# A change to a kernel

A Trainium2 kernel in raw Bass. Each change is traced through the code before it is run; then its result is given, and at the end why.

## The inputs

From the reference program:

~~~python
D_MODEL = 1024
BATCH = 1
SEQ = 256
DEPTH = 1
MIX_WIDTH = D_MODEL
ATT_HEADS = 8
ATT_HEAD_DIM = 64
ATT_W = ATT_HEADS * ATT_HEAD_DIM
ROPE_DIM = ATT_HEAD_DIM // 4
ROPE_THETA = 500000.0
MOBA_BLOCK = 256
MOBA_TOPK = 3
Q_BLOCK = 64
MLSTM_HEADS = 4
MLSTM_QK_DIM = 64
MLSTM_V_DIM = 128
ML_QK_W = MLSTM_HEADS * MLSTM_QK_DIM
ML_V_W = MLSTM_HEADS * MLSTM_V_DIM
MLSTM_CHUNK = 64
D_FF = 4 * D_MODEL
EPS = 1e-6
IN_SPLITS = (ATT_W, ATT_W, ATT_W, ML_QK_W, ML_QK_W, ML_V_W, ML_V_W, MLSTM_HEADS, MLSTM_HEADS)
IN_WIDTH = 3 * ATT_W + 2 * ML_QK_W + 2 * ML_V_W + 2 * MLSTM_HEADS
DEPTH_2 = 2
ATTN_HEADS = 4
HEAD_DIM = 64
ATTN_W = ATTN_HEADS * 2 * HEAD_DIM
ROT_DIM = HEAD_DIM // 4
Q_BLOCK_2 = 128
CONV_W = 512
CONV_K = 31
D_FF_2 = ((int(math.ceil(8 * D_MODEL / 3)) + 255) // 256) * 256
N_BRANCH = 2
Q_OFF = 0
K_OFF = Q_OFF + ATTN_W
V_OFF = K_OFF + ATTN_W
C_OFF = V_OFF + ATTN_W
G_OFF = C_OFF + 2 * CONV_W
N_IN = G_OFF + N_BRANCH * D_MODEL
N_MOD = 6
def setup_inputs(seed=0):
    out = dict(first_inputs(seed))
    for name, value in second_inputs(seed + 1).items():
        if name != "x":
            out[name + "_2"] = value
    return out
def setup_inputs(seed=0):
    import zlib
    import numpy as np
    out = dict(_drawn_inputs(seed))
    spreads = {}
    factors = {'b_igate': 28.357,
     'g_mlstm_out': 3.505,
     'g_mix_post': 3.405,
     'g_mlp_pre': 4.018,
     'g_mlp_post': 4.231,
     'ada_b_2': 3.423,
     'norm1_g_2': 8.0,
     'lambda_q1_2': 6.925,
     'lambda_k1_2': 5.012,
     'subln_g_2': 38.71,
     'dw_conv_b_2': 25.402,
     'conv_ln_g_2': 45.947,
     'conv_ln_b_2': 43.769,
     'norm2_g_2': 8.0,
     'final_g_2': 32.152,
     'lambda_q2_2': 2.698}
    for name, (base, spread) in spreads.items():
        noise = np.random.default_rng([zlib.crc32(name.encode()), seed]).standard_normal(out[name].shape)
        drawn = base * np.exp(spread * noise) if base else spread * noise
        out[name] = __import__('jax').numpy.asarray(drawn.astype(out[name].dtype))
    for name, factor in factors.items():
        out[name] = (out[name] * factor).astype(out[name].dtype)
    return out
~~~

## The kernel

This version passes the check below. Parts that the changes do not touch are left out, as marked.

~~~python
from contextlib import ExitStack
import numpy as np
import concourse.bass as bass
from concourse import mybir
F32 = mybir.dt.float32
F32R = mybir.dt.float32r
I32 = mybir.dt.int32
ALU = mybir.AluOpType
ACT = mybir.ActivationFunctionType
AX = mybir.AxisListType
P = 128
S = 256
TT = S // P
D = 1024
KD = D // P
GF = 512
GT = GF // P
CK = 4
RING = 3
LEAD = 2
EPS = 1e-6
EPS_SUB = 1e-5
QK = 64
# ... lines 24 to 35 stand in the diff
MODS = 48
ADA_W = D
ADA_T = ADA_W // P
ADA_GROUPS = MODS // ADA_T
ADA_RING = 3
ADA_P = KD
# ... lines 42 to 46 left out
C_ID, C_ROT, C_ONE = 0, P, 2 * P
C_ADD, C_MUL, C_FREQ = 3 * P, 6 * P, 9 * P
C_ALL = 9 * P + 1
def constants():
# ... lines 51 to 53 left out
    half = QK // 8
    freq = 500000.0 ** (-np.arange(0, 2 * half, 2, dtype=np.float32) / np.float32(2 * half))
    for p in range(P):
        d = p % QK
        if d < half:
            c[p + half, C_ROT + p] = -1.0
        elif d < 2 * half:
            c[p - half, C_ROT + p] = 1.0
        if d < 2 * half:
            c[p, C_FREQ] = freq[d % half]
# ... lines 64 to 67 left out
    up = (i[:, None] <= i[None, :]).astype(np.float32)
# ... lines 69 to 80 left out
class Own:
    def __init__(self, eng, sem, steps):
        self.eng, self.sem, self.steps, self.n, self.last = eng, sem, steps, Tally(), None
    def __call__(self, ins, name=None, value=None):
        name = name or self.steps
        ins.then_inc(self.sem(name), 1)
        self.last = name, value or self.n(name)
        return self.last[1]
    def settle(self):
        self.eng.wait_ge(self.sem(self.last[0]), self.last[1])
def plan(t):
    chunks, groups = [], {}
    def group(name, w, cols, tiles, start=0):
        _, ids = groups.setdefault(name, (len(groups), []))
        for k in range(start, tiles, CK):
            nk = min(CK, tiles - k)
# ... lines 97 to 128 left out
def two_blocks(nc, t, consts, out):
    chunks, groups = plan(t)
# ... lines 131 to 152 left out
    for name, ap, tiles in srcs:
# ... lines 154 to 157 left out
    for c, (nk, parts) in enumerate(chunks):
        count[c % RING] += 16 * len(parts)
        landed.append(count[c % RING])
    with ExitStack() as ctx:
# ... lines 162 to 166 left out
        def sem(name):
            if name not in sems:
                sems[name] = nc.alloc_semaphore(name)
            return sems[name]
        mm = ps("mm", [P, 4, GF])
        pa = ps("pa", [P, GF])
# ... lines 173 to 180 left out
        act_hi = sb("act_hi", [P, KD, S], F32R)
        act_lo = sb("act_lo", [P, KD, S], F32R)
        hf = sb("hf", [P, 4, S])
        sq = sb("sq", [P, KD, S])
# ... lines 185 to 245 left out
        last = ExitStack()
# ... lines 247 to 253 left out
        ones = cst[:, C_ONE:C_ONE + P]
        def pcols(name):
            at, _, tiles = pack[name]
# ... lines 257 to 262 left out
        def freed(name):
            g = groups[name][0]
            return f"group_free{g % 2}", g // 2 + 1
# ... lines 266 to 270 left out
        def out_chunks(l):
            return sorted(groups[(l, "out", 0)][1] + groups[(l, "out", 1)][1])
        block = ctx.enter_context(nc.Block())
        @block.sync
        def _(sp):
            sp.dma_start(cst[:, 0:C_ADD], consts[:, 0:C_ADD]).then_inc(sem("squares_loaded"), 16)
            for half in range(2):
                f = slice(half * D // 2, (half + 1) * D // 2)
                for tt in range(TT):
                    sp.dma_start(xin[:, tt, f], t["x"][0, tt * P:tt * P + P, f]).then_inc(sem(f"x_loaded{half}"), 16)
# ... lines 281 to 283 left out
            for c, (nk, parts) in enumerate(chunks):
                while j < pieces and ada_pos[j] + 3 == c:
# ... lines 286 to 288 left out
                    src = t["ada_w_2"][i // ADA_GROUPS, k * P:(k + 1) * P, i % ADA_GROUPS * ADA_W:(i % ADA_GROUPS + 1) * ADA_W]
                    sp.dma_start(ada_raw[:, j % ADA_RING, :], src).then_inc(sem(f"ada_loaded{j % ADA_RING}"), 16)
                    j += 1
                if c >= RING:
                    sp.wait_ge(sem("lo_done"), c - RING + 1)
                if c == 2:
                    sp.dma_start(cst[:, C_ADD:], consts[:, C_ADD:]).then_inc(sem("const_loaded"), 16)
                for at, w, src in parts:
                    sp.dma_start(raw[:, c % RING, 0:nk, at:at + w], src).then_inc(sem(f"raw_loaded{c % RING}"), 16)
            for i in range(4):
                kh, tt = i // TT, i % TT
                sp.wait_ge(sem(f"out_ready{kh}"), tt + 1)
                f = slice(kh * GF, kh * GF + GF)
# ... lines 302 to 304 left out
        def _(pe):
            n = Tally()
            def bank(i):
                used = n.seen(f"bank{i}")
                n(f"bank{i}")
                if used:
                    pe.wait_ge(sem(f"bank{i}_free"), used)
                return pa if i == "a" else pv[i]
            def full(ins, i):
# ... lines 314 to 325 stand in the diff
            def chunk(name, j, a_hi, a_lo, token_major=False, ready=None, per=1):
                g, ids = groups[name]
                c = ids[j]
                nk = chunks[c][0]
                if j == 0 and g >= 2:
                    pe.wait_ge(sem(f"group_free{g % 2}"), g // 2)
                pe.wait_ge(sem("lo_done"), c + 1)
                w_hi, w_lo = hi[:, c % RING], lo[:, c % RING]
# ... lines 334 to 339 stand in the diff
                    if token_major:
                        for tt in range(TT):
                            tok = slice(tt * P, tt * P + P)
                            for i, (a, w) in enumerate(((a_hi, w_hi), (a_lo, w_hi), (a_hi, w_lo))):
                                ins = pe.matmul(mm[:, b0 + tt, :], a[:, k, tok], w[:, kk, :], start=(k == 0 and i == 0),
                                                stop=(ends and i == 2), skip_group_check=True)
# ... lines 346 to 356 stand in the diff
                    i = l * ADA_GROUPS + q
                    pe.wait_ge(sem("ada_used"), (i + 1) * ADA_P)
                    b = bank(2)
                    for f in range(ADA_T):
                        ins = pe.matmul(b[:, f:f + 1], ada_acc[:, i % 2, f * P:(f + 1) * P], ones[:, 0:1], start=(f == 0), stop=True,
                                        skip_group_check=True)
                    full(ins, 2)
            def product(name, a_hi, a_lo, **kw):
                for j in range(len(groups[name][1])):
                    chunk(name, j, a_hi, a_lo, **kw)
            def sum_squares():
                bank("a")
                for pair in range(KD // 2):
# ... lines 370 to 375 stand in the diff
                for _ in range(WARM):
                    pe.matmul(pv[1][:, 0:S], ident, cst[:, C_ID:C_ID + S], start=True, stop=True)
            def rope(qk, names="qk"):
                for name in names:
                    for j in range(2):
                        i = 2 * j
                        k = (0 if name == "q" else 4) + 2 * j
                        full(pe.matmul(bank(i)[:], rot, qk[:, k:k + 2, :], start=True, stop=True), i)
            def scores(qk, u):
                b = bank(0)
                r = slice(QK * (u % 2), QK * (u % 2) + QK)
# ... lines 387 to 390 left out
            def turn(p):
                wait("probs_ready")
                b = bank(1)
# ... lines 394 to 397 left out
            def apply_v(pt, v, f0, width, r0, last):
                pe.wait_ge(sem("bank1_free"), turned.pop(0))
                b = bank(2) if r0 == 0 else pv[2]
# ... lines 401 to 403 left out
                if last:
                    full(ins, 2)
            def head_squares():
                wait("hsq_ready")
                full(pe.matmul(bank("a")[:, 0:S], ones, sq[:, 0, :], start=True, stop=True), "a")
            pe.wait_ge(sem("squares_loaded"), 16)
            for j in range(4):
# ... lines 411 to 413 left out
                b = bank(i)
                for a, k in enumerate((2 * j, 2 * j + 1)):
# ... lines 416 to 418 left out
            sum_squares()
            pe.wait_ge(sem("params_loaded"), 16 * (1 + len(srcs[::2])))
            pe.wait_ge(sem("more_params_loaded"), 16 * len(srcs[1::2]))
            b = bank(0)
            pe.transpose(b[:, 0:NROW], rows[0:NROW, :], ident[0:NROW, 0:NROW])
# ... lines 424 to 430 stand in the diff
                ins = pe.transpose(b[:, 32 * i:32 * i + TAPS], cwr[0:TAPS, i // GT, (i % GT) * P:(i % GT + 1) * P], ident[0:TAPS, 0:TAPS])
            full(ins, 2)
            chunk(("in", 1), 0, act_hi, act_lo)
            pe.wait_ge(sem(freed(("in", 0))[0]), freed(("in", 0))[1])
            rope(qk1, "q")
            chunk(("in", 1), 1, act_hi, act_lo)
            pe.wait_ge(sem(freed(("in", 1))[0]), freed(("in", 1))[1])
            rope(qk1, "k")
            chunk(("in", 2), 0, act_hi, act_lo, token_major=True)
            wait("lam_ready")
            full(pe.matmul(bank(2)[:, 0:LAYERS], ones[0:1, :], lams[0:1, 8:8 + LAYERS], start=True, stop=True), 2)
# ... lines 442 to 444 left out
            b = bank(2)
            for k in range(KD):
                ins = pe.matmul(b[0:F0 + MH, 0:S], wg[:, k, :], hng[:, k, :], start=(k == 0), stop=(k == KD - 1))
            full(ins, 2)
            for i in range(UNITS + 1):
                if i < len(todoA):
                    name, j = todoA[i]
                    chunk(name, j, act_hi, act_lo, token_major=name in (("in", 2), ("in", 4)))
# ... lines 453 to 457 left out
                if u == 0:
                    pe.wait_ge(sem(freed(("in", 2))[0]), freed(("in", 2))[1])
# ... lines 460 to 466 left out
            for g in (3, 4):
                pe.wait_ge(sem(freed(("in", g))[0]), freed(("in", g))[1])
            def m_scores(h):
                full(pe.matmul(bank(1)[:], ident[0:4, h:h + 1].to_broadcast([4, P]), gate[:, 2:4, :], start=True, stop=True), 1)
                b = bank(0)
                r = slice(QK * (h % 2), QK * (h % 2) + QK)
# ... lines 473 to 475 left out
            def m_sums(h):
                wait("mweights_ready")
                b = bank(2)
                w = pA[:, h % 2, :]
                f = slice(h * P, (h + 1) * P)
                pe.matmul(b[:, 0:S], mv[:, 0, f], w[:, 0:S], start=True, stop=False, skip_group_check=True)
                pe.matmul(b[:, P:S], mv[:, 1, f], w[:, S:3 * P], start=False, stop=True, skip_group_check=True)
                pe.matmul(b[:, S:2 * S], ones, w[:, 0:S], start=False, stop=False, skip_group_check=True)
                full(pe.matmul(b[:, S + P:2 * S], ones, w[:, S:3 * P], start=False, stop=True, skip_group_check=True), 2)
            m_scores(0)
            for h in range(MH + 1):
# ... lines 487 to 489 left out
                    m_sums(h)
                if h in fill_at:
                    chunk(("out", fill_at[h]), 0, att_hi, att_lo, ready=None if fill_at[h] else "act_ready")
                if h:
# ... lines 494 to 511 stand in the diff
                pe.wait_ge(sem(freed((l, "in", 0))[0]), freed((l, "in", 0))[1])
                rope(qk2, "q")
                chunk((l, "in", 1), 1, act_hi, act_lo)
                chunk((l, "in", 2), 0, act_hi, act_lo, token_major=True)
                pe.wait_ge(sem(freed((l, "in", 1))[0]), freed((l, "in", 1))[1])
                rope(qk2, "k")
                chunk((l, "in", 2), 1, act_hi, act_lo, token_major=True)
                wait("rope_done", 4)
                scores(qk2, 0)
                for i in range(UNITS + 2):
                    if i == CONV_END + 2:
                        wait("csq_ready")
                        b = bank("a")
                        for k in range(GT):
                            ins = pe.matmul(b[:, 0:S], ones, csq[:, k, :], start=(k == 0), stop=(k == GT - 1))
                        full(ins, "a")
                    if i < UNITS:
                        chunk(*todoB(l)[i], act_hi, act_lo)
                    else:
                        chunk((l, "conv", i - UNITS), 0, uc_hi, uc_lo, ready="uc_ready" if i == UNITS else None)
                    if i + 1 < UNITS:
                        scores(qk2, i + 1)
                    if i == CONV_END + 1:
                        wait("conv_done", GT)
                        b = bank(2)
                        for k in range(GT):
                            ins = pe.matmul(b[:, 0:S], ones, cacc[:, k, :], start=(k == 0), stop=(k == GT - 1))
                        full(ins, 2)
                    if i % 2 == 0 and i >= 2:
                        if i == 2:
                            pe.wait_ge(sem(freed((l, "in", 2))[0]), freed((l, "in", 2))[1])
                        apply_v(ptB, v2, (i // 2 - 1) * P, P, 0, True)
                    if i % 2 == 1 and i < UNITS:
                        turn(pB[:, 1, :])
                    if i % 2 == 1 and i >= 3:
                        head_squares()
                product((l, "attn", 0), o_hi, o_lo, ready="o_ready")
                product((l, "attn", 1), o_hi, o_lo)
# ... lines 550 to 563 stand in the diff
                for tt in range(TT):
                    b = bank(to[tt])
                    for k in range(GT):
                        ins = pe.transpose(b[:, k * P:(k + 1) * P], outf[:, GT * kh + k, tt * P:tt * P + P], ident)
                    full(ins, to[tt])
            last_product = (LAYERS - 1, "down", 1)
            for j in range(len(groups[last_product][1])):
                chunk(last_product, j, u_hi, u_lo)
# ... lines 572 to 580 stand in the diff
            full(ins, "a")
            turn_output(1, (1, "a"))
        @block.scalar
        def _(act):
            a = Own(act, sem, "act_step")
            n = Tally()
            def wait(name, by=1):
                act.wait_ge(sem(name), n(name, by))
            def full(i):
                wait(f"bank{i}_full")
                return pa if i == "a" else pv[i]
            def split(c):
                if c >= NCH:
                    return
                act.wait_ge(sem(f"raw_loaded{c % RING}"), landed[c])
                if c >= RING:
                    act.wait_ge(sem("mm_done"), c - RING + 1)
                nk = chunks[c][0]
                a(act.activation(hi[:, c % RING, 0:nk, :], raw[:, c % RING, 0:nk, :], ACT.Copy), "hi_done")
            def steps(name):
                for c in groups[name][1]:
                    split(c + LEAD)
            def complete(name):
                act.wait_ge(sem("mm_done"), groups[name][1][-1] + 1)
                return banks(name)
            def evacuate(name, dst, func=ACT.Copy, scale=1.0):
                a(act.activation(dst, complete(name), func, scale=scale), *freed(name))
            loaded = [None]
            def log_tables():
                if loaded[0] != "log":
                    act.preload_act_table_set("natural_log_exp_and_others")
                loaded[0] = "log"
# ... lines 613 to 615 left out
            def rstd_from(width, eps, slot, n=S):
                log_tables()
                b = full("a")
                a(act.activation(rstd[:, slot, 0:n], b[:, 0:n], ACT.Ln, scale=1.0 / width, bias=small[:, eps:eps + 1]), "banka_free")
                a.settle()
                a(act.activation(rstd[:, slot, 0:n], rstd[:, slot, 0:n], ACT.Exp, scale=-0.5), "rstd_ready")
            def squares_of_x(ready="x_ready"):
                log_tables()
                for pair in range(KD // 2):
# ... lines 625 to 635 stand in the diff
            def exps(u, s, p):
                wait("max_ready")
                i = u % 2
                for q, (lo_, hi_) in enumerate(((0, P), (P, 3 * P))):
                    a(act.activation(p[:, i, lo_:hi_], s[:, i, lo_:hi_], ACT.Exp, scale=-1.0, bias=small[:, 2 + 2 * i + q:3 + 2 * i + q],
# ... lines 641 to 643 left out
            for r, ap, tiles in list(pack.values())[::2]:
                act.dma_start(rows[r:r + tiles, :], ap.rearrange("(r p) -> r p", p=P)).then_inc(sem("params_loaded"), 16)
# ... lines 646 to 648 left out
            squares_of_x("x_tiles_ready")
# ... lines 650 to 658 left out
            steps(("in", 0))
            evacuate(("in", 0), qk1[:, 0:4, :])
            split(groups[("in", 1)][1][0] + LEAD)
            wait("angles_ready")
            a(act.activation(tabs[:, :, :], tabs[:, :, :], other(ACT.Sin)), "tables_ready")
            split(groups[("in", 1)][1][1] + LEAD)
# ... lines 665 to 713 left out
            def post_norm(stage):
                log_tables()
                src = complete((stage, 0))
                for b in range(2):
                    a(act.activation(sq[:, 2 * b:2 * b + 2, :], src[:, b, :].rearrange("p (a s) -> p a s", a=2), ACT.Square), "sq_ready")
                wait("half_done")
                src = banks((stage, 1))
                for b in range(2):
                    if b:
                        complete((stage, 1))
                    a(act.activation(sq[:, 4 + 2 * b:6 + 2 * b, :], src[:, b, :].rearrange("p (a s) -> p a s", a=2), ACT.Square), "sq_ready")
                rstd_from(D, 0, 0)
            for c in groups[("out", 0)][1][1:] + groups[("out", 1)][1][1:]:
                split(c + LEAD)
            post_norm("out")
            squares_of_x()
            rstd_from(D, 0, 1)
            high_of_norm(lambda k: hf[:, k % 4, :])
            for g in range(8):
                steps(("up", g))
                if g:
                    act.wait_ge(sem("u_ready"), g)
                a(act.activation(sq[:, 0:4, :], complete(("up", g)), ACT.Relu), *freed(("up", g)))
                a.settle()
                a(act.activation(sq[:, 4:8, :], sq[:, 0:4, :], ACT.Square))
                a.settle()
                a(act.activation(u_hi[:, 4 * g:4 * g + 4, :], sq[:, 4:8, :], ACT.Copy), "u_hi_ready")
            steps(("down", 0))
# ... lines 742 to 748 stand in the diff
                evacuate((l, "in", 3), cu[:, :, TAPS - 1:])
                steps((l, "in", 4))
                evacuate((l, "in", 4), csq[:, :, :], other(ACT.Tanh), 0.5)
                for g in (0, 1):
                    steps((l, "in", g))
                    evacuate((l, "in", g), qk2[:, 4 * g:4 * g + 4, :])
                steps((l, "in", 2))
                evacuate((l, "in", 2), v2[:, :, :])
                exps(0, sB, pB)
                for i in range(UNITS + 2):
                    if i < UNITS:
                        name, j = todoB(l)[i]
                        split(groups[name][1][j] + LEAD)
                    else:
                        split(groups[(l, "conv", i - UNITS)][1][0] + LEAD)
                    if i + 1 < UNITS:
                        exps(i + 1, sB, pB)
                    if i == CONV_END + 1:
                        wait("centred")
                        a(act.activation(csq[:, :, :], cacc[:, :, :], ACT.Square), "csq_ready")
                    if i % 2 == 0 and i >= 2:
                        wait("o_f32_ready")
                        a(act.activation(sq[:, 0, :], oB[:], ACT.Square), "hsq_ready")
                    if i == CONV_END + 2:
                        rstd_from(GF, 1, 1)
                        for k in range(GT + 1):
                            if k < GT:
                                wait("ln_ready")
                                silu_at = a(act.activation(csq[:, k, :], cacc[:, k, :], other(ACT.Silu), bias=pcols(("lnb", l))[:, k:k + 1]), "uc_f32_ready")
                            if k:
                                act.wait_ge(sem("uc_f32_ready"), silu_at - (k < GT))
# ... lines 780 to 785 left out
                    if i < UNITS and j == 1:
                        g = name[2] - 5
                        evacuate(name, gates[:, 4 * g:4 * g + 4, :], other(ACT.Tanh), 0.5)
                        log_tables()
                    if i % 2 == 1 and i >= 3:
                        high(hf[:, h % 2, :], o_hi[:, h, :], "on_ready", "o_hi_ready")
                for half in range(2):
                    steps((l, "attn", half))
                    for pair in (2 * half, 2 * half + 1):
                        k = slice(2 * pair, 2 * pair + 2)
# ... lines 796 to 802 stand in the diff
                    steps((l, "ffn", g))
                    a(act.activation(sq[:, 0:2, :], complete((l, "ffn", g))[:, 0, :], other(ACT.Silu)), "silu_gate_ready")
# ... lines 805 to 811 stand in the diff
                a(act.activation(outt[:, tt, GF:], full(i)[:], ACT.Copy, scale=rstd[:, 1, tt:tt + 1]), "out_ready1")
        @block.gpsimd
        def _(pool):
            p = Own(pool, sem, "pool_step")
            for r, ap, tiles in list(pack.values())[1::2]:
                pool.dma_start(rows[r:r + tiles, :], ap.rearrange("(r p) -> r p", p=P)).then_inc(sem("more_params_loaded"), 16)
            pairs = lamr[:].rearrange("o (l c) i d -> o l c i d", c=2)
            for i, name in enumerate(("lambda_q1_2", "lambda_k1_2", "lambda_q2_2", "lambda_k2_2")):
# ... lines 820 to 822 left out
            p.settle()
            for r, col, bias in ((0, 3072, "b_igate"), (F0, 3072 + MH, "b_fgate")):
                pool.dma_start(wg[:, :, r:r + MH], t["w_in"][0, :, col:col + MH].rearrange("(k p) f -> p k f", p=P)).then_inc(sem("gate_weights_loaded"), 16)
                pool.dma_start(gbias[r:r + MH, :], t[bias].rearrange("o h -> h o")).then_inc(sem("gate_weights_loaded"), 16)
        @block.vector
        def _(dve):
            v = Own(dve, sem, "dve_step")
            n = Tally()
            def wait(name, by=1):
                dve.wait_ge(sem(name), n(name, by))
            def full(i):
                wait(f"bank{i}_full")
                return pv[i]
            def link(ins, name=None, value=None):
                v(ins, name, value)
                v.settle()
            def split(c):
# ... lines 840 to 842 left out
                nk = chunks[c][0]
# ... lines 844 to 851 left out
            def ada_piece(j):
# ... lines 853 to 859 left out
                else:
                    link(dve.scalar_tensor_tensor(out=acc, in0=w, scalar=ca[:, 1, k:k + 1], in1=acc, op0=ALU.mult, op1=ALU.add), "ada_used")
            def advance(c):
                split(c + LEAD)
                ada_columns(c - 1)
                for j in range(pieces):
                    if ada_pos[j] == c:
                        ada_piece(j)
            def steps(name):
                for c in groups[name][1]:
                    advance(c)
            def complete(name):
                dve.wait_ge(sem("mm_done"), groups[name][1][-1] + 1)
                return banks(name)
            def low(src, d_hi, d_lo, hi_done, done, scale=None, shift=None):
                wait(hi_done)
                h = d_hi.bitcast(F32)
                if scale is not None:
                    ins = dve.scalar_tensor_tensor(out=d_lo, in0=src, scalar=scale, in1=h, op0=ALU.mult, op1=ALU.subtract)
                elif shift is not None:
                    ins = dve.scalar_tensor_tensor(out=d_lo, in0=src, scalar=shift, in1=h, op0=ALU.add, op1=ALU.subtract)
                else:
                    ins = dve.tensor_tensor(d_lo, src, h, ALU.subtract)
                v(ins, done)
# ... lines 884 to 890 stand in the diff
                        v.settle()
                    v(dve.scalar_tensor_tensor(out=dst(k), in0=x[:, k, :], scalar=gain[:, k:k + 1], in1=rstd[:, slot, :],
                                               op0=ALU.mult, op1=ALU.mult), "hf_ready")
                    if k >= 2:
                        low_part(k - 2)
                low_part(KD - 2)
                low_part(KD - 1)
                v.settle()
            def conv_work(l):
                for j in range(TAPS):
                    for k in range(GT):
                        w = convw[:, GT * l + k, j:j + 1]
                        src = cu[:, k, j:j + S]
                        name = "conv_done" if j == TAPS - 1 else f"conv_step{k}"
                        if j == 0:
                            v(dve.tensor_scalar(cacc[:, k, :], src, w, pcols(("convb", l))[:, k:k + 1], ALU.mult, ALU.add), name)
                        else:
                            dve.wait_ge(sem(f"conv_step{k}"), v.n.seen(f"conv_step{k}"))
                            v(dve.scalar_tensor_tensor(out=cacc[:, k, :], in0=src, scalar=w, in1=cacc[:, k, :], op0=ALU.mult, op1=ALU.add), name)
                        yield
            def softmax_max(u, s):
                b = full(0)
                i = u % 2
                for q, (lo_, hi_) in enumerate(((0, P), (P, 3 * P))):
                    v(dve.tensor_tensor_reduce(out=s[:, i, lo_:hi_], in0=b[:, lo_:hi_], in1=cst[:, C_ADD + lo_:C_ADD + hi_], scale=-SCALE,
                                               scalar=FAR, op0=ALU.add, op1=ALU.min, accum_out=small[:, 2 + 2 * i + q:3 + 2 * i + q]),
                      "bank0_free" if q else None)
                v.settle()
                dve.sem_inc(sem("max_ready"), 1)
            def rope(qk, blk, names="qk"):
                for j in [j for j in range(4) if "qqkk"[j] in names]:
# ... lines 922 to 924 left out
                    k = slice(2 * j, 2 * j + 2)
                    sn = tabs[:, blk, 0:S].unsqueeze(1).to_broadcast([P, 2, S])
                    cs = tabs[:, blk, S:2 * S].unsqueeze(1).to_broadcast([P, 2, S])
                    v(dve.tensor_tensor(z, b[:].rearrange("p (a s) -> p a s", a=2), sn, ALU.mult), f"bank{i}_free")
                    link(dve.tensor_tensor(qk[:, k, :], qk[:, k, :], cs, ALU.mult))
                    link(dve.tensor_tensor(qk[:, k, :], qk[:, k, :], z, ALU.add), "rope_done")
            def reduce_angles(i, ang):
                tmp, r = hf[:, 0, :], hf[:, 1, :]
                link(dve.tensor_scalar(tmp, ang, 1.0 / (2.0 * np.pi), MAGIC, ALU.mult, ALU.add))
                link(dve.tensor_scalar(tmp, tmp, MAGIC, None, ALU.subtract))
                link(dve.scalar_tensor_tensor(out=r, in0=tmp, scalar=-TWO_PI[0], in1=ang, op0=ALU.mult, op1=ALU.add))
                link(dve.scalar_tensor_tensor(out=r, in0=tmp, scalar=-TWO_PI[1], in1=r, op0=ALU.mult, op1=ALU.add))
                link(dve.scalar_tensor_tensor(out=r, in0=tmp, scalar=-TWO_PI[2], in1=r, op0=ALU.mult, op1=ALU.add))
                link(dve.tensor_scalar(tabs[:, i, 0:S], r, BEFORE_PI, -BEFORE_PI, ALU.min, ALU.max))
                link(dve.scalar_tensor_tensor(out=r, in0=tabs[:, i, 0:S], scalar=-1.0, in1=tabs[:, i, 0:S], op0=ALU.mult, op1=ALU.max))
                link(dve.tensor_scalar(tabs[:, i, S:2 * S], r, -1.0, PI / 2, ALU.mult, ALU.add), "angles_ready" if i else None)
            v(dve.memset(small[:, 0:1], EPS))
            v(dve.memset(small[:, 1:2], EPS_SUB), "eps_ready")
            for j in range(4):
                i = 2 * (j % 2)
                b = full(i)
# ... lines 946 to 951 stand in the diff
            v(dve.tensor_copy(parT[:], b[:, 0:NROW]))
            link(dve.tensor_copy(adabT[:], b[:, P:P + NMOD]), "bank0_free")
            dve.sem_inc(sem("c_loaded"), 1)
            split(0)
# ... lines 956 to 958 left out
            link(dve.tensor_scalar(ca[:, 0, :], ca[:, 0, :], 1.0, None, ALU.add))
# ... lines 960 to 963 left out
            v(dve.tensor_reduce(lams[0:1, 0:4], lamp[0:1, :, :], AX.X, ALU.add), "lam_dots_ready")
# ... lines 965 to 967 left out
            steps(("in", 0))
            v(dve.tensor_scalar(convw[:], full(2)[:, 0:32 * LAYERS * GT].rearrange("p (i j) -> p i j", j=32)[:, :, 0:TAPS], 0.5, None, ALU.mult), "bank2_free")
# ... lines 970 to 972 left out
            link(dve.tensor_scalar(lams[0:1, 8:9], lams[0:1, 8:9], -LAMBDA_INIT[0], None, ALU.add))
            v(dve.tensor_scalar(lams[0:1, 9:10], lams[0:1, 9:10], -LAMBDA_INIT[1], None, ALU.add), "lam_ready")
# ... lines 975 to 979 left out
            advance(groups[("in", 1)][1][0])
# ... lines 981 to 1052 left out
            def m_final(h):
# ... lines 1054 to 1057 left out
                dve.wait_ge(sem(freed(("in", 5))[0]), freed(("in", 5))[1])
                v(dve.scalar_tensor_tensor(out=hf[:, i, :], in0=mo[:, h, :], scalar=1.0, in1=hf[:, 2 + i, :], op0=ALU.add, op1=ALU.mult), "of_ready", MH + h + 1)
                low(hf[:, i, :], act_hi[:, 4 + h, :], act_lo[:, 4 + h, :], "act_hi_ready", "act_ready")
                v.settle()
            m_args(0)
            m_weights(0)
            for h in range(MH + 1):
                if h in fill_at:
                    split(groups[("out", fill_at[h])][1][0] + LEAD)
                if h + 1 < MH:
                    m_args(h + 1)
                    m_weights(h + 1)
                if h < MH:
# ... lines 1071 to 1079 stand in the diff
                    for a in range(2):
                        k = 2 * pair + a
                        f = k % GT
                        ins = dve.scalar_tensor_tensor(out=hf[:, f, :], in0=tile_of(src, f), scalar=gain[:, k:k + 1], in1=rstd[:, 0, :],
                                                       op0=ALU.mult, op1=ALU.mult)
                        v(ins, *(freed(name) if f == GT - 1 else ()))
                    v.settle()
                    k, f = slice(2 * pair, 2 * pair + 2), slice(2 * (pair % 2), 2 * (pair % 2) + 2)
                    link(dve.tensor_tensor(x[:, k, :], x[:, k, :], hf[:, f, :], ALU.add), "x_ready")
            for c in groups[("out", 0)][1][1:] + groups[("out", 1)][1][1:]:
                advance(c)
            post_norm("out", pcols("g_mix_post"))
            normalise(pcols("g_mlp_pre"), 1, lambda k: hf[:, k % 4, :])
            for g in range(8):
                steps(("up", g))
                k = slice(4 * g, 4 * g + 4)
                low(sq[:, 4:8, :], u_hi[:, k, :], u_lo[:, k, :], "u_hi_ready", "u_ready")
                v.settle()
            steps(("down", 0))
            steps(("down", 1))
            post_norm("down", pcols("g_mlp_post"))
            def update(name, half, gain):
                src = banks(name)
# ... lines 1103 to 1115 stand in the diff
                mod = [modT[:, l * MODS + i * KD:l * MODS + (i + 1) * KD] for i in range(6)]
                gain1, gate1, gain2, gate2 = (cols[:, 8 * i:8 * i + 8] for i in range(4))
                v(dve.scalar_tensor_tensor(out=gain1, in0=mod[1], scalar=1.0, in1=pcols(("norm1", l)), op0=ALU.add, op1=ALU.mult))
                link(dve.tensor_scalar(gate1, mod[2], 1.0, None, ALU.add))
                normalise(gain1, 1, lambda k: hf[:, k % 4, :], shift=mod[0])
                steps((l, "in", 3))
                steps((l, "in", 4))
                link(dve.memset(cu[:, :, 0:TAPS - 1], 0.0))
                name, value = freed((l, "in", 4))
                dve.wait_ge(sem(name), value)
                u = cu[:, :, TAPS - 1:]
                link(dve.scalar_tensor_tensor(out=u, in0=csq[:], scalar=1.0, in1=u, op0=ALU.add, op1=ALU.mult))
                conv = conv_work(l)
                def taps(count):
                    for _ in range(count):
                        next(conv, None)
                for c, before, name, after in zip(sum((groups[(l, "in", g)][1] for g in range(3)), []), TAPS_BEFORE, ROPE_AT, TAPS_AFTER):
# ... lines 1133 to 1138 left out
                def low_of_head(h):
                    low(hf[:, h % 2, :], o_hi[:, h, :], o_lo[:, h, :], "o_hi_ready", "o_ready")
                    v.settle()
                def gate_branch(branch, half):
                    at = (8 if branch == "conv" else 0) + 4 * half
                    g = gates[:, at:at + 4, :]
                    link(dve.scalar_tensor_tensor(out=g, in0=g, scalar=1.0, in1=complete((l, branch, half)).rearrange("p b (a s) -> p (b a) s", a=2),
                                                  op0=ALU.add, op1=ALU.mult), *freed((l, branch, half)))
                for i in range(UNITS + 2):
# ... lines 1148 to 1178 left out
                    if i <= CONV_END:
                        taps(TAPS_PER_UNIT)
                    if i == CONV_END + 2:
                        wait("rstd_ready")
                        for k in range(GT):
                            v(dve.scalar_tensor_tensor(out=cacc[:, k, :], in0=cacc[:, k, :], scalar=pcols(("lng", l))[:, k:k + 1], in1=rstd[:, 1, :],
                                                       op0=ALU.mult, op1=ALU.mult), "ln_ready")
                        for k in range(GT):
                            low(csq[:, k, :], uc_hi[:, k, :], uc_lo[:, k, :], "uc_hi_ready", "uc_ready")
                        v.settle()
# ... lines 1189 to 1198 left out
                for half in range(2):
                    steps((l, "attn", half))
                    gate_branch("attn", half)
                    pairs = [slice(2 * pair, 2 * pair + 2) for pair in (2 * half, 2 * half + 1)]
                    for k in pairs:
# ... lines 1204 to 1213 stand in the diff
                    steps((l, "ffn", g))
                    src = complete((l, "ffn", g))
                    wait("silu_gate_ready")
                    link(dve.tensor_tensor(sq[:, 4:6, :], sq[:, 0:2, :], src[:, 1, :].rearrange("p (a s) -> p a s", a=2), ALU.mult), *freed((l, "ffn", g)))
                    dve.sem_inc(sem("u_f32_ready"), 1)
                    k = slice(2 * g, 2 * g + 2)
                    low(sq[:, 4:6, :], u_hi[:, k, :], u_lo[:, k, :], "u_hi_ready", "u_ready")
# ... lines 1221 to 1228 stand in the diff
            wait("rstd_ready")
            for tt in range(TT):
                v(dve.tensor_scalar(outt[:, tt, 0:GF], full(2 * tt)[:], rstd[:, 1, tt:tt + 1], None, ALU.mult), "out_ready0")
_INS = ["x", "positions", "g_mix_pre", "w_in", "b_igate", "b_fgate", "g_mlstm_out", "w_out", "g_mix_post", "g_mlp_pre",
        "w_up", "w_down", "g_mlp_post", "c_2", "positions_2", "ada_w_2", "ada_b_2", "norm1_g_2", "w_in_2",
# ... lines 1234 to 1254 left out
~~~

## The check

Each version is built for the chip and then run in the instruction-level simulator with its race detector on. The run must end, and the outputs must be finite and agree with the reference within bounds. A version can fail by a data race, a semaphore race, a deadlock, NaN or inf, wrong values, a read of memory that it has not written, or a refusal by the build. The simulator fills memory that was never written with NaN and refuses most reads of bytes that still belong to an earlier tile. The race detector takes semaphore waits and drains, with what follows from them, as order. Queue order serves between TensorE's matmuls and transposes, except in the row-tile case below; on another engine it does not order a compute instruction's write after an earlier compute instruction's read, whatever the distance. It also counts as data races, when nothing orders them, two engines on one PSUM bank and 32-partition quadrant, reads included; two matmuls from different row tiles of one tiling mode into one bank and quadrant; and two Pool instructions in which different Q7 cores both read or both write the same 16 partitions, the cores being counted from each operand's start partition. A wait on an engine's compute instruction covers its earlier compute instructions. Most reads of SBUF or PSUM bytes last written under another tensor's name are refused, padding included.

## Change 1, to the kernel above

~~~diff
--- before.py
+++ after.py
@@ -24,12 +24,12 @@
 SCALE = QK ** -0.5
 ATTN_HEADS = 4
 FAR = 3e38
-TAPS_BEFORE, ROPE_AT, TAPS_AFTER = (13, 13, 9, 12, 7, 12), ("", "", "q", "", "k", ""), (0, 0, 2, 0, 2, 0)
-TAPS_PER_UNIT = 9
+TAPS_BEFORE, ROPE_AT, TAPS_AFTER = (13, 13, 9, 8, 0, 8), ("", "", "q", "", "k", ""), (0, 0, 2, 0, 2, 0)
+TAPS_PER_UNIT = 12
 CONV_END = 5
 UNITS = 8
 TAPS = 31
-WARM = 6
+WARM = 4
 MH = 4
 F0 = 32
 LAYERS = 2
@@ -314,12 +314,13 @@
                 ins.then_inc(sem(f"bank{i}_full"), 1)
             def wait(name, by=1):
                 pe.wait_ge(sem(name), n(name, by))
-            def tile_products(b0, slot, kk, k, tiles, a_hi, a_lo, ends):
+            def tile_products(b0, slot, kk, k, tiles, a_hi, a_lo, ends, which=range(3)):
                 w_hi, w_lo = hi[:, slot], lo[:, slot]
                 for f in tiles:
                     o = mm[:, b0 + f // 2, (f % 2) * S:(f % 2) * S + S]
                     fs = slice(f * P, f * P + P)
-                    for i, (w, a) in enumerate(((w_hi, a_hi), (w_hi, a_lo), (w_lo, a_hi))):
+                    for i in which:
+                        w, a = ((w_hi, a_hi), (w_lo, a_hi), (w_hi, a_lo))[i]
                         ins = pe.matmul(o, w[:, kk, fs], a[:, k, :], start=(k == 0 and i == 0 and f % 2 == 0),
                                         stop=(ends and i == 2), skip_group_check=True)
                 return ins
@@ -334,6 +335,12 @@
                 b0 = 2 * (g % 2)
                 for kk in range(nk):
                     k = CK * j + kk
+                    if ready == "norm_ready":
+                        wait("norm_hi_ready")
+                        tile_products(b0, c % RING, kk, k, range(GT), a_hi, a_lo, False, (0, 1))
+                        wait("norm_ready")
+                        ins = tile_products(b0, c % RING, kk, k, range(GT), a_hi, a_lo, j == len(ids) - 1 and kk == nk - 1, (2,))
+                        continue
                     if ready and k % per == 0:
                         wait(ready)
                     ends = j == len(ids) - 1 and kk == nk - 1
@@ -346,11 +353,11 @@
                     elif not (name in ahead_of_norm and j == len(ids) - 1):
                         ins = tile_products(b0, c % RING, kk, k, range(GT), a_hi, a_lo, ends)
                 if name in ahead_of_norm and j == len(ids) - 1:
-                    for pair in range(2):
+                    for tiles, done in (((0, 1), "half_done"), ((2,), "most_done"), ((3,), None)):
                         for kk in range(nk):
-                            ins = tile_products(b0, c % RING, kk, CK * j + kk, (2 * pair, 2 * pair + 1), a_hi, a_lo, kk == nk - 1)
-                        if pair == 0:
-                            ins.then_inc(sem("half_done"), 1)
+                            ins = tile_products(b0, c % RING, kk, CK * j + kk, tiles, a_hi, a_lo, kk == nk - 1)
+                        if done:
+                            ins.then_inc(sem(done), 1)
                 ins.then_inc(sem("mm_done"), 1)
                 if c in ada_at:
                     l, q = ada_at[c]
@@ -370,6 +377,17 @@
                     wait("sq_ready")
                     for k in (2 * pair, 2 * pair + 1):
                         ins = pe.matmul(pa[:, 0:S], ones, sq[:, k, :], start=(k == 0), stop=(k == KD - 1))
+                full(ins, "a")
+            def sum_squares_late(last=((6,), (7,))):
+                bank("a")
+                wait("sq_added")
+                for k in (0, 1):
+                    ins = pe.matmul(pa[:, 0:S], ones, sq[:, k, :], start=(k == 0), stop=False)
+                n("sq_ready", 2)
+                for tiles in ((4, 5),) + last:
+                    wait("sq_ready")
+                    for k in tiles:
+                        ins = pe.matmul(pa[:, 0:S], ones, sq[:, k, :], start=False, stop=(k == KD - 1))
                 full(ins, "a")
             def keep_warm():
                 pe.wait_ge(sem("bank1_free"), n.seen("bank1"))
@@ -424,7 +442,7 @@
             full(pe.transpose(b[:, P:P + NMOD], adab[0:NMOD, :], ident[0:NMOD, 0:NMOD]), 0)
             wait("positions_ready")
             full(pe.matmul(bank(0)[:], ones[0:1, :], posf[0:1, :], start=True, stop=True), 0)
-            product(("in", 0), act_hi, act_lo, ready="act_ready")
+            product(("in", 0), act_hi, act_lo, ready="norm_ready")
             pe.wait_ge(sem("conv_weights_loaded"), 32)
             b = bank(2)
             for i in range(LAYERS * GT):
@@ -494,18 +512,24 @@
                     head_squares()
             for half in range(2):
                 chunk(("out", half), 1, act_hi, act_lo, ready=None if half else "act_ready")
-            for _ in range(2):
-                sum_squares()
+            for late in (True, False):
+                if late:
+                    sum_squares_late(((6, 7),))
+                else:
+                    sum_squares()
                 keep_warm()
             for g in range(8):
-                product(("up", g), act_hi, act_lo, ready="act_ready" if g == 0 else None)
+                product(("up", g), act_hi, act_lo, ready="norm_ready" if g == 0 else None)
             product(("down", 0), u_hi, u_lo, ready="u_ready", per=4)
             product(("down", 1), u_hi, u_lo)
-            for _ in range(2):
-                sum_squares()
+            for late in (True, False):
+                if late:
+                    sum_squares_late(((6, 7),))
+                else:
+                    sum_squares()
                 keep_warm()
             for l in range(LAYERS):
-                product((l, "in", 3), act_hi, act_lo, ready="act_ready")
+                product((l, "in", 3), act_hi, act_lo, ready="norm_ready")
                 for g in (4, 0):
                     product((l, "in", g), act_hi, act_lo)
                 chunk((l, "in", 1), 0, act_hi, act_lo)
@@ -550,14 +574,14 @@
                 for j in range(2):
                     for half in range(2):
                         chunk((l, "out", half), j, act_hi, act_lo, ready=None if half else "mixed_split", per=2)
-                sum_squares()
+                sum_squares_late()
                 keep_warm()
                 for g in range(11):
-                    product((l, "ffn", g), act_hi, act_lo, ready="act_ready" if g == 0 else None)
+                    product((l, "ffn", g), act_hi, act_lo, ready="norm_ready" if g == 0 else None)
                 product((l, "down", 0), u_hi, u_lo, ready="u_ready", per=2)
                 if l < LAYERS - 1:
                     product((l, "down", 1), u_hi, u_lo)
-                    sum_squares()
+                    sum_squares_late()
                     keep_warm()
             def turn_output(kh, to):
                 wait("outf_ready", GT)
@@ -572,9 +596,12 @@
                 if j == 3:
                     turn_output(0, (0, 2))
             bank("a")
-            for pair in range(KD // 2):
-                wait("sq_ready")
-                for k in (2 * pair, 2 * pair + 1):
+            wait("sq_added")
+            n("sq_ready", 2)
+            for tiles in ((0, 1), (4, 5), (6,), (7,)):
+                if tiles != (0, 1):
+                    wait("sq_ready")
+                for k in tiles:
                     for tt in range(TT):
                         ins = pe.matmul(pa[:, tt:tt + 1], sq[:, k, tt * P:tt * P + P], ones[:, 0:1], start=(k == 0 and tt == 0),
                                         stop=(k == KD - 1), skip_group_check=True)
@@ -625,11 +652,19 @@
                     wait(ready)
                     k = slice(2 * pair, 2 * pair + 2)
                     a(act.activation(sq[:, k, :], x[:, k, :], ACT.Square), "sq_ready")
+            def squares_late(name):
+                log_tables()
+                for k in (slice(0, 2), slice(2, 4), slice(4, 6), slice(6, 7), slice(7, 8)):
+                    if k.stop < KD:
+                        wait("x_ready")
+                    else:
+                        act.wait_ge(sem(freed(name)[0]), freed(name)[1])
+                    a(act.activation(sq[:, k, :], x[:, k, :], ACT.Square), "sq_ready")
             def high_of_norm(src, shift=None):
                 for k in range(KD):
                     wait("hf_ready")
                     bias = shift[:, k:k + 1] if shift is not None else 0.0
-                    a(act.activation(act_hi[:, k, :], src(k), ACT.Identity, bias=bias), "act_hi_ready")
+                    a(act.activation(act_hi[:, k, :], src(k), ACT.Identity, bias=bias), "norm_hi_ready")
             def high(src, dst, ready, done, scale=1.0):
                 wait(ready)
                 a(act.activation(dst, src, ACT.Copy, scale=scale), done)
@@ -742,7 +777,8 @@
             steps(("down", 1))
             post_norm("down")
             for l in range(LAYERS):
-                squares_of_x()
+                if l == 0:
+                    squares_of_x()
                 rstd_from(D, 0, 1)
                 high_of_norm(lambda k: hf[:, k % 4, :], shift=modT[:, l * MODS:l * MODS + KD])
                 steps((l, "in", 3))
@@ -796,7 +832,7 @@
                         high(gates[:, k, :], act_hi[:, k, :], "mixed_ready", "mixed_hi_ready", scale=0.5)
                 for c in out_chunks(l):
                     split(c + LEAD)
-                squares_of_x()
+                squares_late((l, "out", 1))
                 rstd_from(D, 0, 0)
                 high_of_norm(lambda k: hf[:, k % 4, :], shift=modT[:, l * MODS + 3 * KD:l * MODS + 4 * KD])
                 for g in range(11):
@@ -805,7 +841,7 @@
                     high(sq[:, 4:6, :], u_hi[:, 2 * g:2 * g + 2, :], "u_f32_ready", "u_hi_ready")
                 for half in range(2):
                     steps((l, "down", half))
-            squares_of_x()
+                squares_late((l, "down", 1))
             rstd_from(D, 0, 1, TT)
             a.settle()
             for tt, i in enumerate((1, "a")):
@@ -884,7 +920,7 @@
             def normalise(gain, slot, dst, shift=None):
                 wait("rstd_ready")
                 def low_part(k):
-                    low(dst(k), act_hi[:, k, :], act_lo[:, k, :], "act_hi_ready", "act_ready",
+                    low(dst(k), act_hi[:, k, :], act_lo[:, k, :], "norm_hi_ready", "norm_ready",
                         shift=shift[:, k:k + 1] if shift is not None else None)
                 for k in range(KD):
                     if k >= 4:
@@ -946,6 +982,7 @@
                 v(dve.tensor_copy(x[:, 2 * j:2 * j + 2, :], b[:].rearrange("p (a s) -> p a s", a=2)), f"bank{i}_free")
                 v.settle()
                 dve.sem_inc(sem("x_tiles_ready"), 1)
+            n("sq_ready", 4)
             wait("pos_loaded", 32)
             v(dve.tensor_copy(posf[0:1, :], posi[0:1, :]), "positions_ready")
             b = full(0)
@@ -1071,9 +1108,16 @@
                     m_out(h)
                 if h:
                     m_final(h - 1)
+            def add_squares(rest):
+                wait("sq_ready", 2)
+                v(dve.tensor_tensor(sq[:, 0:2, :], sq[:, 0:2, :], sq[:, 2:4, :], ALU.add), "sq_added")
+                n("sq_ready", rest)
             def post_norm(stage, gain):
+                add_squares(2)
                 wait("rstd_ready")
                 n("half_done")
+                n("most_done")
+                n("sq_ready", 4)
                 for pair in range(KD // 2):
                     name = (stage, pair // 2)
                     src = complete(name)
@@ -1103,13 +1147,16 @@
                 for f in range(GT):
                     if half and f == 0:
                         wait("half_done")
-                    elif f == (2 if half else 0):
+                    elif half and f == 2:
+                        add_squares(3)
+                        wait("most_done")
+                    elif f == (3 if half else 0):
                         complete(name)
                     k = GT * half + f
                     ins = dve.scalar_tensor_tensor(out=x[:, k, :], in0=tile_of(src, f), scalar=gain[:, k:k + 1], in1=x[:, k, :],
                                                    op0=ALU.mult, op1=ALU.add)
-                    v(ins, *(freed(name) if f == GT - 1 else ()))
-                    if f % 2:
+                    v(ins, *(freed(name) if f == GT - 1 else ("x_ready",) if half and f == 2 else ()))
+                    if f % 2 and not (half and f == 3):
                         v.settle()
                         dve.sem_inc(sem("x_ready"), 1)
             for l in range(LAYERS):
@@ -1204,10 +1251,11 @@
                         v(dve.tensor_tensor(gates[:, k, :], gates[:, k, :], gates[:, 8 + k.start:8 + k.stop, :], ALU.add), "mixed_ready")
                     for k in pairs:
                         low(gates[:, k, :], act_hi[:, k, :], act_lo[:, k, :], "mixed_hi_ready", "mixed_split", scale=0.5)
-                for c in out_chunks(l):
+                for c in out_chunks(l)[:-1]:
                     advance(c)
-                for half in range(2):
-                    update((l, "out", half), half, gate1)
+                update((l, "out", 0), 0, gate1)
+                update((l, "out", 1), 1, gate1)
+                advance(out_chunks(l)[-1])
                 link(dve.scalar_tensor_tensor(out=gain2, in0=mod[4], scalar=1.0, in1=pcols(("norm2", l)), op0=ALU.add, op1=ALU.mult))
                 normalise(gain2, 0, lambda k: hf[:, k % 4, :], shift=mod[3])
                 for g in range(11):
@@ -1221,8 +1269,12 @@
                     v.settle()
                 link(dve.tensor_scalar(gate2, mod[5], 1.0, None, ALU.add))
                 for half in range(2):
-                    steps((l, "down", half))
+                    ids = groups[(l, "down", half)][1]
+                    for c in ids[:len(ids) - half]:
+                        advance(c)
                     update((l, "down", half), half, gate2)
+                    if half:
+                        advance(ids[-1])
                     if l == LAYERS - 1:
                         for k in range(GT * half, GT * half + GT):
                             v(dve.tensor_scalar(outf[:, k, :], x[:, k, :], pcols("final")[:, k:k + 1], None, ALU.mult), "outf_ready")
~~~

### Trace

1. Hunks in order, no judgement.
- Constants: `TAPS_BEFORE`, `TAPS_PER_UNIT`, `WARM`.
- `tile_products`: new `which`, with operand pairs reordered to hi·hi, lo·hi, hi·lo.
- `chunk`: a `norm_ready` path with waits on `norm_hi_ready` and `norm_ready`. The ahead-of-norm tail is split into tiles (0,1), (2,), (3,), with semaphores `half_done` and `most_done`.
- PE: new `sum_squares_late` on bank pa, using `sq_added`; callers are switched; the final column sums skip sq tiles 2 and 3.
- ACT: `squares_late` with five squares; `high_of_norm` increments `norm_hi_ready`; `squares_of_x` runs only for l == 0.
- DVE: `normalise` semaphores renamed; tally skip of 4; `add_squares`; `post_norm` tallies; `update` waits on `most_done` before f == 2, and `x_ready` is attached to f == 2; some `advance` calls come after `update`.

2. Taps. Does the convolution still finish? There are 31·4 = 124 generator steps. Before: 13+13+9+12+7+12 = 66, plus TAPS_AFTER 4, plus 6·9 = 54, giving 124. After: 13+13+9+8+0+8 = 51, plus 4, plus 6·12 = 72, giving 127. `next(conv, None)` absorbs the surplus 3, and `conv_done` still gets its 4 increments. The count is sufficient.

3. Product order. Tile f takes i = 0, 1 and later i = 2. `start` needs k == 0, i == 0 and an even f, so each bank is cleared once, by its even tile's first matmul. The odd tile's first matmul finds its bits clear and overwrites, as the Trainium skill's PSUM page gives it. The later `(2,)` call has start False and accumulates. All three products are present: w_hi·a_hi, w_lo·a_hi, w_hi·a_lo. The arithmetic stands.

4. `norm_ready` counts. `high_of_norm` makes 8 increments of `norm_hi_ready` per norm. DVE's `low_part` waits on one per k and increments `norm_ready`. PE waits once on each for k = 0..7. Could DVE stall at k >= 4 on PE? Part of that code is unprinted, but `low_part(k - 2)` depends only on ACT, and PE feeds nothing back into it. No cycle appears.

5. `sq_ready` in the post-norm stages. After the x tiles the total is 4. DVE skips 4, then `wait("sq_ready", 2)` asks for 6, meaning squares 0:2 and 2:4 are written. It adds them into sq[:, 0:2] and increments `sq_added`; `rest` = 2 takes the tally to 8, and the following `n("sq_ready", 4)` to 12. PE: 4, then 6 through `n`, 7 for tiles (4, 5), 8 for (6, 7), then `sum_squares` to 12. The "down" stage reaches 20 on both sides. The in-place add has PE reading only after `sq_added`. These agree.

6. `sq_ready` in the layers. `squares_late` gives 5 increments. DVE: 20, wait 22, rest 3, total 25. PE: skip 2, then (4,5), (6,), (7,), total 25. The `x_ready` supply from `update` is f = 1 and f = 3 of half 0, then f = 1 and f = 2 of half 1: four. ACT consumes four and takes the fifth from `freed(name)`. DVE stops at f == 2 for two squares that need only the `x_ready` increments of half 0. No deadlock follows.

7. Moved `advance`. Does the last chunk of a half-1 group have its low part when `update` waits for it? `advance(c)` does `split(c + LEAD)`, so the last chunk was split two advances earlier. `update` therefore does not wait on the postponed advance.

8. The tail of the ahead-of-norm group. Which banks do the three portions touch? `o = mm[:, b0 + f // 2, (f % 2) * S:(f % 2) * S + S]`, where mm is [P, 4, 512] fp32. One mm index is 2048 bytes, exactly one bank. Tiles 0 and 1 are in bank b0. Tile 2 is bank b0+1, columns 0:256, and tile 3 is bank b0+1, columns 256:512. With b0 = 0 these are mm bank 1 twice; with b0 = 2, mm bank 3 twice.

The old split at `half_done` fell on a bank boundary. The new `most_done` falls inside a bank.

9. PE trip on (l, "out", 1), last chunk, nk = 4. Tiles (0,1): 24 matmuls, `half_done`. Tile 2: 12 matmuls, the last increments `most_done`. Tile 3: 12 more matmuls into the same bank, the last increments `mm_done`. Nothing on PE waits between `most_done` and tile 3.

10. DVE trip in `update((l, "out", 1), 1, gate1)`. At f = 2 it runs `add_squares(3)`, then `wait("most_done")`, then the `scalar_tensor_tensor` whose `in0=tile_of(src, f)` reads tile 2. `complete(name)`, the wait on `mm_done`, comes only at `elif f == (3 if half else 0)`. So the f = 2 read of bank b0+1 follows the tile 2 matmuls but has no order against the 12 tile 3 matmuls into that bank.

Could `add_squares` supply one? It waits on ACT squares of x tiles 0..3, which depend on half 0 updates, not on this chunk's end. `tile_of` is unprinted, but tile 2 was written by PE to bank b0+1, so any correct read of it lands there.

Both accesses cover all 128 partitions, so every quadrant is shared. The skill's PSUM page says a TensorE write and a VectorE read on one bank × quadrant collide even at disjoint columns. The check counts that pair as a data race.

11. Is this path taken? `ahead_of_norm` is defined in unprinted lines, yet `update` with half 1 waited for `half_done` before the change, and only that branch increments it. The layer groups of half 1 must therefore be members. `post_norm` is different: it tallies `most_done` and reads through `complete`, and ACT reads bank 1 there after `complete((stage, 1))`, so the first block is clean.

12. Remaining places. In the final sums, tiles (0,1), (4,5), (6,), (7,) match five squares less the added pair. The `advance` for the last chunk leaves that data order intact. `sq[:, 0:2]` is rewritten for the next stage only after later `x_ready` waits, which trail PE's use.

13. Weighing. Counts, arithmetic and progress hold in the printed lines. The fault is the tile 2 read in `update` sharing a bank with the unfinished tile 3 matmuls, and no semaphore orders the pair on any schedule. It should first be met in layer 0's "out" half 1. The forecast is a data race by PSUM bank conflict.

Verdict before the run: it fails with a data race (chance of passing: 4 in 100).

### Result

The version failed with a data race.

~~~text
PsumBankConflict: PSUM bank conflict (core 0): DVE READ(mm) and the earlier PE WRITE(mm) both use PSUM bank 1, partitions 0-31, and nothing orders them: the earlier instruction is PE instruction #3682 and engine DVE is only synchronized with PE instructions through #3670.
Prior Instruction I-4666 :  PE Matmult out=[dt.float32@mm_set+768:[[2048, 128], [1, 256]]] in=[dt.float32r@act_lo_set+1792:[[2048, 128], [1, 256]], dt.float32r@hi_set+3968:[[6144, 128], [1, 128]]] start_tensor_calc=False stop_tensor_calc=True tile_size=(128, 128) tile_position=(0, 0)  update:S[mm_done]++1
Current Instruction I-12048 : DVE TensorScalarPtr wait:S[most_done]>=3 out=[dt.float32@x_set+1536:[[2048, 128], [1, 256]]] in=[dt.float32@mm_set+512:[[2048, 128], [1, 256]], dt.float32@cols_set+14:[[40, 128], [1, 1]], dt.float32@x_set+1536:[[2048, 128], [1, 256]]] op0=AluOpType.mult reverse0=False op1=AluOpType.add reverse1=False apply_transpose=False is_tensor_scalar_addr=False is_scalar_tensor_tensor=True is_tensor_tensor_scan=False negate_second_output=False  update:S[x_ready]++1
~~~

## Trying a fix

Steps 8 to 10 found this fault. I-4666 is tile 3's last matmul (`mm_set+768`, `mm_done`); I-12048 is `update`'s tile 2 read (`mm_set+512`, `most_done>=3`), both in bank 1. PE order through #3670 must reach #3682, so the read needs `complete(name)`.

~~~diff
--- before.py
+++ after.py
@@ -354,5 +354,5 @@
                         ins = tile_products(b0, c % RING, kk, k, range(GT), a_hi, a_lo, ends)
                 if name in ahead_of_norm and j == len(ids) - 1:
-                    for tiles, done in (((0, 1), "half_done"), ((2,), "most_done"), ((3,), None)):
+                    for tiles, done in (((0, 1), "half_done"), ((2, 3), None)):
                         for kk in range(nk):
                             ins = tile_products(b0, c % RING, kk, CK * j + kk, tiles, a_hi, a_lo, kk == nk - 1)
@@ -1117,5 +1117,4 @@
                 wait("rstd_ready")
                 n("half_done")
-                n("most_done")
                 n("sq_ready", 4)
                 for pair in range(KD // 2):
@@ -1150,6 +1149,6 @@
                     elif half and f == 2:
                         add_squares(3)
-                        wait("most_done")
-                    elif f == (3 if half else 0):
+                        complete(name)
+                    elif f == 0:
                         complete(name)
                     k = GT * half + f
@@ -1277,4 +1276,5 @@
                         advance(ids[-1])
                     if l == LAYERS - 1:
+                        v.settle()
                         for k in range(GT * half, GT * half + GT):
                             v(dve.tensor_scalar(outf[:, k, :], x[:, k, :], pcols("final")[:, k:k + 1], None, ALU.mult), "outf_ready")
~~~

`mm_done` covers tiles 2 and 3, and the last chunk's low part precedes `update`, so waiting creates no cycle; early squares and postponed advances stay. The change also dropped the settle after f == 3, leaving the final `outf` reads of x[:, 6] and x[:, 7] probably unordered; `v.settle()` mends that. `x_ready` and `sq_ready` counts are unchanged. The remaining risk is a hidden race in unprinted lines. Chance of passing: 86 in 100.

The patched version passed the check.

The run confirms that the patched version passes in the simulator; it was not run on a chip. Waiting for `mm_done` before tile 2 cures the fault and gives up the overlap of DVE's tile 2 update with tile 3's matmuls. The early squares and postponed `advance` calls stay. No run tested `v.settle()` alone, so the forecast's second race is unproven; in half 0 that settle is redundant.

## Why change 1 failed

The check and the Trainium skill's PSUM page decide this by bank and quadrant, not by address. Before the change f == 2 waited for `mm_done`, and `half_done` fell on a bank boundary. A chip can meet the fault where the read and the matmuls overlap in time: for such accesses the page measured `PSUM_COLLISION`, status 1004 and mostly wrong read data, disjoint columns included.

The trace in hindsight. The trace's forecast was right, and by the real cause. Step 8 located the split inside a bank, and step 10 found no wait covering tile 3.

Step 12 is false in "leaves that data order intact". `if f % 2 and not (half and f == 3)` also removes `v.settle()` after x tiles 6 and 7. In the last layer's "down" half 1, `outf` then reads both, and no printed line between settles them: likely a second race, which no run showed. What `advance` calls is partly left out. The patched version adds `v.settle()` before these reads, which closes it. Step 12's last sentence is also too narrow: after a layer's "out" stage `sq[:, 0:2]` is rewritten by the ffn `Silu`, which waits for `mm_done` through `complete`, not for `x_ready`. That wait still trails PE's use, so no race follows there.

Step 4 is wrong that part of the k >= 4 code is unprinted: the diff hunk ends at `if k >= 4:` and the printed kernel goes on with `v.settle()`, a wait on DVE's own work, so its conclusion stands. Step 11's `ahead_of_norm` rested on left-out lines; the message settles it for layer 0's "out" half 1.

To carry over. When a change signals part of a matmul group early so that another engine may read it, map each tile to its PSUM bank and check every later matmul into the same bank and 32-partition quadrant, even in other columns. Each must be ordered against the read: either the reader waits for it, or it waits for the read.
